# A change to a kernel

A Trainium2 kernel in Tile. Each change is traced through the code before it is run; then its result is given, and at the end why.

## The inputs

From the reference program:

~~~python
D_MODEL = 1024
BATCH = 1
SEQ = 1024
DEPTH = 2
HEAD_DIM = 64
ATTN_HEADS = 8
ATTN_KV_HEADS = 2
ATTN_GROUP = ATTN_HEADS // ATTN_KV_HEADS
WINDOW = 128
ATTN_BLOCK = 128
ROPE_THETA = 10000.0
RET_HEADS = 4
RET_DK = 64
RET_DV = 64
RET_CHUNK = 128
GLA_HEADS = 4
GLA_DK = 32
GLA_DV = 64
GLA_CHUNK = 64
GLA_GATE_RANK = 16
GLA_GATE_NORMALIZER = 16.0
EPS = 1e-6
ATTN_W = ATTN_HEADS * HEAD_DIM
RET_W = RET_HEADS * RET_DV
GLA_W = GLA_HEADS * GLA_DV
D_MIX = ATTN_W + RET_W + GLA_W
IN_SIZES = (
    ATTN_HEADS * HEAD_DIM, ATTN_KV_HEADS * HEAD_DIM, ATTN_KV_HEADS * HEAD_DIM, ATTN_W,
    RET_HEADS * RET_DK, RET_HEADS * RET_DK, RET_HEADS * RET_DV, RET_W,
    GLA_HEADS * GLA_DK, GLA_HEADS * GLA_DK, GLA_HEADS * GLA_DV, GLA_W,
    GLA_GATE_RANK,
)
D_IN = sum(IN_SIZES)
IN_SPLITS = [int(s) for s in np.cumsum(IN_SIZES)[:-1]]
kernel_name = "hymba_style_swa_retention_gla_hybrid"
_drawn_inputs = setup_inputs
def setup_inputs(seed: int = 0) -> dict:
    key = jax.random.key(seed)
    ks = jax.random.split(key, 16)
    f32 = jnp.float32
    x = jax.random.normal(ks[0], (BATCH, SEQ, D_MODEL), f32)
    c = jax.random.normal(ks[1], (BATCH, D_MODEL), f32)
    positions = jnp.broadcast_to(jnp.arange(SEQ, dtype=jnp.int32)[None, :], (BATCH, SEQ))
    w_mod = jax.random.normal(ks[2], (DEPTH, D_MODEL, 3 * D_MODEL), f32) * (0.5 * D_MODEL ** -0.5)
    b_mod = jax.random.normal(ks[3], (DEPTH, 3 * D_MODEL), f32) * 0.01
    pre_norm_gain = 1.0 + 0.02 * jax.random.normal(ks[4], (DEPTH, D_MODEL), f32)
    post_norm_gain = 1.0 + 0.02 * jax.random.normal(ks[5], (DEPTH, D_MODEL), f32)
    w_in = jax.random.normal(ks[6], (DEPTH, D_MODEL, D_IN), f32) * (D_MODEL ** -0.5)
    attn_sinks = 0.5 * jax.random.normal(ks[7], (DEPTH, ATTN_HEADS), f32)
    gla_gate_w = jax.random.normal(ks[8], (DEPTH, GLA_GATE_RANK, GLA_HEADS * GLA_DK), f32) * (GLA_GATE_RANK ** -0.5)
    gla_gate_b = 0.01 * jax.random.normal(ks[9], (DEPTH, GLA_HEADS * GLA_DK), f32)
    gla_norm_gain = 1.0 + 0.02 * jax.random.normal(ks[10], (DEPTH, GLA_DV), f32)
    w_out = jax.random.normal(ks[11], (DEPTH, D_MIX, D_MODEL), f32) * (D_MIX ** -0.5)
    return {"x": x, "c": c, "positions": positions, "w_mod": w_mod, "b_mod": b_mod,
            "pre_norm_gain": pre_norm_gain, "post_norm_gain": post_norm_gain, "w_in": w_in,
            "attn_sinks": attn_sinks, "gla_gate_w": gla_gate_w, "gla_gate_b": gla_gate_b,
            "gla_norm_gain": gla_norm_gain, "w_out": w_out}
def setup_inputs(seed=0):
    import zlib
    import numpy as np
    out = dict(_drawn_inputs(seed))
    spreads = {}
    factors = {'b_mod': 2.88,
     'pre_norm_gain': 3.588,
     'post_norm_gain': 6.445,
     'attn_sinks': 22.73,
     'gla_gate_b': 8.0,
     'gla_norm_gain': 8.0}
    for name, (base, spread) in spreads.items():
        noise = np.random.default_rng([zlib.crc32(name.encode()), seed]).standard_normal(out[name].shape)
        drawn = base * np.exp(spread * noise) if base else spread * noise
        out[name] = __import__('jax').numpy.asarray(drawn.astype(out[name].dtype))
    for name, factor in factors.items():
        out[name] = (out[name] * factor).astype(out[name].dtype)
    return out
~~~

## The kernel

This version passes the check below. Parts that the changes do not touch are left out, as marked.

~~~python
import math
from contextlib import ExitStack
import numpy as np
import concourse.bass as bass
import concourse.tile as tile
from concourse import bass_utils, mybir
from concourse._compat import with_exitstack
F32 = mybir.dt.float32
F32R = mybir.dt.float32r
I32 = mybir.dt.int32
AF = mybir.ActivationFunctionType
ALU = mybir.AluOpType
AX = mybir.AxisListType
P = 128
D = 1024
S = 1024
DEPTH = 2
NT = S // P
NP_ = NT // 2
KT = D // P
# ... lines 21 to 37 left out
SLOT = KT * 512
WIDE = KT * 544
# ... lines 40 to 43 left out
TOK = ((1, 2, 3, 4), (3, 4, 0, 1))
PLACE = []
for _t, _w in zip(TOK, (0, 2)):
    PLACE.append(dict(gg=_w, rg=5, rq=6, rk=_w, rv=5, gqk=6, gv=_w, kv=5, aq0=6, aq1=_w, ag0=5, ag1=_w,
                      o0=_t[0], o1=_t[1], o2=5, o3=6))
LOG_CLAMP = -24.0
def host_constants():
    f = np.float32
    c = {}
    c["ident"] = np.eye(P, dtype=f)
    i = np.arange(P)
    rope = np.power(f(10000.0), -np.arange(0, 64, 2, dtype=f) / f(64))
    ret = f(1.0) / np.power(f(10000.0), np.arange(32, dtype=f) / f(31))
    freq = np.concatenate([rope, ret]).astype(f)
    c["freq"] = np.broadcast_to(freq, (P, 64)).copy()
    c["causal"] = (i[:, None] <= i[None, :]).astype(f)
    c["mask2"] = ((i[:, None] <= i[None, :]) & (i[:, None] // 32 == i[None, :] // 32)).astype(np.int32)
    c["curmask"] = (i[:, None] >= i[None, :]).astype(np.int32)
    gam = 1.0 - 2.0 ** (-5.0 - np.arange(4, dtype=np.float64))
# ... lines 63 to 65 left out
    cdt = np.zeros((P, 2), f)
# ... lines 67 to 69 left out
    c["ones"] = np.ones((P, 4), f)
    r = np.ones((P, 256), f)
    r[:, ::32] = 0.0
    c["rmask"] = r
    c["hmask"] = (i[:, None] // 32 == np.arange(4)[None, :]).astype(f)
    return c
CONSTS = host_constants()
CNAMES = list(CONSTS)
@with_exitstack
# ... lines 79 to 85 stand in the diff
    bp = ctx.enter_context(tc.tile_pool(name="big", bufs=1))
    gp = ctx.enter_context(tc.tile_pool(name="work", bufs=2))
    ps = ctx.enter_context(tc.tile_pool(name="psum", bufs=3, space=bass.MemoryType.PSUM))
    dr = ctx.enter_context(tc.tile_pool(name="dram", bufs=1, space=bass.MemoryType.DRAM))
    uid = [0]
    def nm(s):
        uid[0] += 1
        return f"{s}_{uid[0]}"
    def mod_stage():
        return gp.tile([P, 512], F32, tag="sm8", name=nm("ms"), bufs=BMOD)
    def t2(dt=F32):
        return gp.tile([P, 512], dt, tag="t2", name=nm("t2"), bufs=B2)
    def t1(dt=F32):
        return gp.tile([P, 256], dt, tag="t1", name=nm("t1"), bufs=B1)
    def stage():
        return gp.tile([P, 512], F32, tag="st", name=nm("st"), bufs=BST)
    def small(w, dt=F32):
        return gp.tile([P, w], dt, tag="sm", name=nm("sm"), bufs=BS)
    def scores(name):
        t = gp.tile([P, 528], F32, tag="smx", name=nm(name), bufs=SMB)
        return t[:, 0:516].rearrange("p (h q) -> p h q", h=4)
    def mm():
        return ps.tile([P, 512], F32, tag="mm", name=nm("mm"), bufs=MMB)
    def aux(dt=F32):
# ... lines 110 to 116 stand in the diff
    def both(x, y):
        return bass.AP(x.tensor, x.offset, [x.ap[0], (y.offset - x.offset, 2), (1, 256)])
    def eng(k):
        return G if EN[k] == "G" else V
    def copy(k, dst, src):
        if EN[k] == "A":
            A.activation(dst, src, AF.Copy)
        else:
            V.tensor_copy(dst, src)
    def dma(k, dst, src):
        {"S": nc.sync, "A": A, "P": G}[EN[k]].dma_start(dst, src)
    def h4(ap):
        return ap.rearrange("p (h q) -> p h q", h=4)
    clk = [0.0]
    jobs = []
    flags = {}
    def mult(dst, lhsT, rhs, start, stop, cost=None):
        T.matmul(dst, lhsT, rhs, start=start, stop=stop)
        if cost is not None:
            clk[0] += cost
            return
        n = 1
        for d in rhs.shape[1:]:
            n *= d
        c = n / 2400.0
        if rhs.dtype == F32R:
            c = max(c, 0.107 if lhsT.shape[-1] > 64 else 0.055)
        else:
            c = max(4 * c, 0.21 if n > 2 else 0.03)
        clk[0] += c
    def transp(dst, src, idn):
        T.transpose(dst, src, idn)
        clk[0] += 0.056 if src.dtype == F32R else 0.109
    def lat(key, l):
        return L[key + "@1"] if l and key + "@1" in L else L[key]
    def job(gen):
        jobs.append([clk[0], None, gen])
    def flag(name, lat=0.0):
        flags[name] = clk[0] + lat
    def ready(j):
        need = j[1]
        if need is not None and need not in flags:
# ... lines 159 to 170 left out
    def pump():
        moved = True
        while moved:
            moved = False
            for j in list(jobs):
                r = ready(j)
                if r is not None and r <= clk[0]:
                    step(j)
                    moved = True
                    break
    def await_flag(name):
        while name not in flags or flags[name] > clk[0]:
# ... lines 183 to 197 left out
    ident = cload("ident", eng=A)
    ones = cload("ones", eng=A)
    allones = ones[:, 0:1].to_broadcast((P, P))
    pos_i = gp.tile([8, P], I32, tag="t1", name="posi", bufs=B1)
    A.dma_start(pos_i, pos_in.rearrange("o (t p) -> (o t) p", p=P))
    freq = cload("freq", eng=A)
    c_act = cp.tile([P, 8], F32, name="c_act")
    th0 = small(8)
    A.activation(th0, c_nat, AF.Tanh, scale=0.5)
# ... lines 207 to 211 left out
    mixS = dr.tile([NT, P, 2, KT, P], F32, name="mixS")
    mixF = dr.tile([NT, P, KT, P], F32, name="mixF")
    aoS = dr.tile([NT, P, 4, P], F32, name="aoS")
    sgS = dr.tile([NT, P, 256], F32, name="sgS")
    srS = dr.tile([NT, P, 256], F32, name="srS")
# ... lines 217 to 219 left out
    modc = {}
    modg = {}
    def mod_rows(l, j, eng=nc.sync):
        rows = t1()[0:16, 0:P]
        eng.dma_start(rows[0:8, :], b_mod[l:l + 1, j * D:(j + 1) * D].rearrange("o (k p) -> (o k) p", p=P))
        eng.dma_start(rows[8:16, :], pre_g[l:l + 1, :].rearrange("o (k p) -> (o k) p", p=P))
        return rows
    def mod_rows_t(rows, pool=aux):
        pr = pool()
        transp(pr[:, 0:16], rows, ident[0:16, 0:16])
        rc = small(16)
        V.tensor_copy(rc, pr[:, 0:16])
        return rc
    def mod_cols(l, j, hh, pm, rc):
        res = modc[(l, j)]
        ks = slice(4 * hh, 4 * hh + 4)
        if j == 0:
            V.tensor_tensor(res[:, ks], pm[:, 0:4], rc[:, ks], ALU.add)
        else:
            col = small(4)
            V.tensor_tensor(col, pm[:, 0:4], rc[:, ks], ALU.add)
# ... lines 241 to 291 stand in the diff
            rows = mod_rows(l, j)
            yield lat("mod1", l)
            rc = mod_rows_t(rows)
        else:
            res = cp.tile([P, D], F32, name=nm("modg"), tag="modg")
            modg[l] = res
        for hh in range(2):
            c0 = j * D + 512 * hh
            acc = gp.tile([P, 512], F32, tag="acc", name=nm("acc"), bufs=1)
            if j == 2:
                G.memset(acc, 0.0)
                nc.sync.dma_start(acc[0:1, :], b_mod[l:l + 1, c0:c0 + 512])
            for k in range(KT):
                wt = mod_stage()
                dma("lwm", wt, w_mod[l, j, hh, :, k, :])
                if k == 0 and j < 2:
                    V.tensor_scalar(acc, wt, c_act[:, k:k + 1], None, ALU.mult)
                else:
                    V.scalar_tensor_tensor(acc, wt, c_act[:, k:k + 1], acc, ALU.mult, ALU.add)
                yield lat("mod2", l)
            yield lat("mod3", l)
            pm = aux()
            if j < 2:
                for b in range(4):
                    mult(pm[:, b:b + 1], acc[:, b * P:(b + 1) * P], ones[:, 0:1], True, True)
                mod_cols(l, j, hh, pm, rc)
                if j == 0:
                    flag(("modh", l, hh), lat("mod4", l))
            else:
                mult(pm, allones, acc, True, True)
                gain = mod_stage()
                nc.sync.dma_start(gain, post_g[l:l + 1, 512 * hh:512 * hh + 512].to_broadcast((P, 512)))
                V.tensor_tensor(res[:, 512 * hh:512 * hh + 512], pm, gain, ALU.mult)
            yield lat("mod5", l)
        flag(("mod", l, j), lat("mod6", l))
    def mod_all(l, js, after=None):
        if after is not None:
            yield (0.0, after)
        for j in js:
            yield from mod_third(l, j)
    sincos = cp.tile([P, NT, 2, 64], F32, name="sincos")
    TWO_PI = 2.0 * math.pi
    def cw_consts(scale):
        rest = TWO_PI
        cs = []
        for _ in range(4):
# ... lines 338 to 340 left out
            cs.append(v)
            rest -= v
        return [v * scale for v in cs]
    MAGIC = 1.5 * 2.0 ** 23
    posr = gp.tile([8, P], F32, tag="t1", name="posr", bufs=B1)
    V.tensor_copy(posr, pos_i)
    pposf = aux()
    transp(pposf[:, 0:8], posr, ident[0:8, 0:8])
    posf = small(8)
    V.tensor_copy(posf, pposf[:, 0:8])
    def tables():
# ... lines 352 to 360 stand in the diff
        V.tensor_scalar(nn, nn, MAGIC, None, ALU.subtract)
        yield
        for cv in cw_consts(4096.0):
            V.scalar_tensor_tensor(ang, nn, -cv, ang, ALU.mult, ALU.add)
            yield
        V.tensor_scalar(n2, ang, 1.0 / TWO_PI, MAGIC, ALU.mult, ALU.add)
        yield
        V.tensor_scalar(n2, n2, MAGIC, None, ALU.subtract)
        yield
        for i, cv in enumerate(cw_consts(1.0)):
            V.scalar_tensor_tensor(red, n2, -cv, red if i else ang, ALU.mult, ALU.add)
            yield
        V.tensor_scalar(red, red, PIF, -PIF, ALU.min, ALU.max)
        yield
        rv = red.rearrange("p (t k) -> p t k", t=NT)
        sn, cs = sincos[:, :, 0, :], sincos[:, :, 1, :]
        A.activation(cs, rv, AF.Sin, scale=0.5)
        A.activation(sn, rv, AF.Sin)
        V.scalar_tensor_tensor(cs, cs, -2.0, cs, ALU.mult, ALU.mult)
        yield
        V.tensor_scalar(cs, cs, 1.0, None, ALU.add)
    def tables_T():
        tbs = []
        for i in range(2):
            yield L["tt1"] if i == 0 else L["tt2"]
            pt = aux()
            for t in range(4):
                transp(pt[:, t * P:(t + 1) * P], sincos[:, 4 * i + t].rearrange("p s k -> p (s k)"), ident)
            tb = t2()
            A.activation(tb, pt, AF.Copy, scale=0.125)
            ts = slice(512 * i, 512 * i + 512)
            nc.sync.dma_start(tabS[:, :, :, ts].rearrange("s c k n -> (s c k) n"), tb)
            tbs.append(tb)
        yield L["tt3"]
        for b in range(4):
            nc.sync.dma_start(tab[32 * b:32 * b + 32], tabS[:, 1].rearrange("s k n -> k s n"))
        flag("tab", L["tt6"])
        for i in range(2):
            for h in range(4):
                yield L["tt4"]
                for j in range(2):
                    nc.sync.dma_start(tabA[h, :, j, 512 * i:512 * i + 512], tbs[i][64 * j:64 * j + 32])
    gnc = cp.tile([P, DEPTH], F32, name="gnc")
# ... lines 404 to 406 left out
    def convert():
        conv, st = flying.pop(0)
        conv(*st)
    def loader(l):
        while queue or flying:
            if queue:
                n, issue, conv = queue.pop(0)
                while flying and sum(len(s) for _, s in flying) + n > LAG + 1:
                    convert()
                flying.append((conv, issue()))
                yield lat("ld1", l)
            else:
                convert()
                yield lat("ld2", l)
        loading[0] = False
    loading = [False]
    def drain():
        while queue:
            n, issue, conv = queue.pop(0)
            while flying and sum(len(s) for _, s in flying) + n > LAG + 1:
                convert()
            flying.append((conv, issue()))
        while flying:
            convert()
    def request(l, n, issue, conv):
        queue.append((n, issue, conv))
        if not loading[0]:
            loading[0] = True
            job(loader(l))
# ... lines 436 to 441 stand in the diff
        src = w_out[l] if name[0] == "o" else w_in[l]
        wt = unit(l, name)
        sv = src[ORDER[name]]
        def issue(kc):
            st = stage().rearrange("p (k n) -> p k n", k=2)
            dma("lw", st, sv[:, 2 * kc:2 * kc + 2, :])
            return (st,)
        def conv(kc, st):
            hi, lo = (wt[:, a, 2 * kc:2 * kc + 2, 0:256] for a in range(2))
            if name[0] == "o" and kc == 3:
                A.activation(hi, st, AF.Copy, scale=gnc[:, l:l + 1])
                V.scalar_tensor_tensor(lo, st, gnc[:, l:l + 1], f(hi), ALU.mult, ALU.subtract)
            else:
                if first == 0:
                    A.activation(hi, st, AF.Copy)
                elif first == 1:
                    V.tensor_copy(hi, st)
                else:
                    copy(f"whi{kc}", hi, st)
# ... lines 461 to 478 stand in the diff
        return arenas[n][:, o:o + KT * 512].rearrange("p (a k n) -> p a k n", a=2, k=4)
    def sw_load(k, i, j):
        st = stage()
        dma("lw", st, w_last[j, 4 * i + k])
        return st
    def sw_split(name, k, st, key):
        w = sw(name)
        copy("sh" + key, w[:, 0, k], st)
        eng("sl" + key).tensor_tensor(w[:, 1, k], st, f(w[:, 0, k]), ALU.subtract)
    def sw_diff(dst, i, k, x, y):
        if i and k > 1:
            V.scalar_tensor_tensor(dst, x, gnc[:, DEPTH - 1:DEPTH], y, ALU.mult, ALU.subtract)
        else:
            eng("sd").tensor_tensor(dst, x, y, ALU.subtract)
    def sw_first(name):
        def conv(k, x, y=None):
            if y is not None:
                sw_diff(x, 0, k, x, y)
            if name[0] == "W" and name[1] == "1" and k > 1:
                w, g = sw(name), gnc[:, DEPTH - 1:DEPTH]
                A.activation(w[:, 0, k], x, AF.Copy, scale=g)
                V.scalar_tensor_tensor(w[:, 1, k], x, g, f(w[:, 0, k]), ALU.mult, ALU.subtract)
            else:
                sw_split(name, k, x, f"w{k}")
            if k == 3:
                flag(("sw", name))
        for k in range(4):
            if name == "T1":
                request(DEPTH - 1, 2, lambda k=k: (sw_load(k, 0, 1), sw_load(k, 0, 0)), lambda *s, k=k: conv(k, *s))
# ... lines 508 to 525 left out
    def accum(dst, lhs_of, rhs_of, ks=range(KT)):
        q = 0
        for a, b in PASSES:
            for k in ks:
                mult(dst, lhs_of(a, k), rhs_of(b, k), q == 0 and ks[0] == 0, q == 3 * len(ks) - 1 and ks[-1] == KT - 1)
                q += 1
                if q % (CHUNK if len(dst.shape) == 2 else CHUNK // 2 + 1) == 0:
                    pump()
    def project(dst, l, t, w, n=256, ks=range(KT)):
        if ks[-1] == KT - 1:
            await_flag(("hT", l, t))
        c = slice((t % 2) * P, (t % 2) * P + P)
        h = hT[(l, t // 2)]
        accum(dst, lambda a, k: h[:, a, k, c], lambda b, k: w[:, b, k, 0:n], ks)
    def project_T(pm, l, hf, w, c):
        h0, h1 = hT[(l, 2 * hf)], hT[(l, 2 * hf + 1)]
        accum(pm.rearrange("p (s n) -> p s n", s=2), lambda a, k: w[:, a, k, c:c + P],
              lambda b, k: both(h0[:, b, k, :], h1[:, b, k, :]))
    def project_P(pm, l, p, w, c):
        h = hT[(l, p)]
        accum(pm, lambda a, k: w[:, a, k, c:c + P], lambda b, k: h[:, b, k, 0:256])
    def rstd_of(ss, w, scale, eps):
        r = small(w)
        if isinstance(eps, float):
            V.tensor_scalar(r, ss, scale, eps, ALU.mult, ALU.add)
        else:
            V.scalar_tensor_tensor(r, ss, scale, eps, ALU.mult, ALU.add)
        G.tensor_tensor(r, r, mhalf[:, :w], ALU.pow)
        return r
    def rstd2(ss):
        sst = small(1)
# ... lines 557 to 667 stand in the diff
    rmask = cload("rmask")
    hmask = cload("hmask")
    reps = cload("reps")
    vdec = cload("vdec")
# ... lines 672 to 679 stand in the diff
        gat.append(gp.tile([P, NT * P], F32R, tag="kT1", name=nm("gaT"), bufs=1)[:, 0:512])
        G.memset(f(gat[-1]), 1.0)
# ... lines 682 to 685 left out
    def gla_tiles():
        for b in range(2):
            z_ = mix_tile(F32).rearrange("p a k q -> p (a k q)")
# ... lines 689 to 696 left out
    sinkn = small(16)
    nc.sync.dma_start(sinkn, sinks.rearrange("(o a) b -> o (a b)", o=1).to_broadcast((P, 16)))
    for l in range(DEPTH):
# ... lines 700 to 702 left out
    gwf = t1()
    G.memset(gwf, 0.0)
    for l in range(DEPTH):
        c = slice(P * l, P * l + P)
# ... lines 707 to 725 left out
    def new_kv():
        kv.clear()
        kv["kT"] = [gp.tile([P, NT * P], F32R, tag=f"kT{a}", name=nm("kT"), bufs=1) for a in range(2)]
# ... lines 729 to 771 left out
        for hf in range(2):
# ... lines 773 to 803 left out
        mx = small(4)
        V.tensor_reduce(mx, sm, AX.X, ALU.max, negate=True)
# ... lines 806 to 862 left out
    def silu2(pg):
        th = t1()
        A.activation(th, pg, AF.Tanh, scale=0.5)
        sg = t1()
        V.scalar_tensor_tensor(sg, th, 1.0, pg, ALU.add, ALU.mult)
        return sg
    def gla_logits(l, t, pg, pa):
        ga = small(16)
        A.activation(ga, pa, AF.Copy)
        g3 = gp.tile([P, 3, 16], F32R, tag="ga", name=nm("ga"), bufs=6)
        G.tensor_copy(g3[:, 0:3:2], ga.unsqueeze(1).to_broadcast((P, 2, 16)))
        G.tensor_tensor(g3[:, 1], ga, f(g3[:, 0]), ALU.subtract)
        dma("ssg", sgS[t], silu2(pg))
        yield lat("gz1", l)
        if t >= 4:
            yield (0.0, ("z", l, 0))
        pt = aux()
        transp(pt[0:48, 0:P], f(g3).rearrange("p a n -> p (a n)"), ident)
        A.activation(gat[l][0:48, (t % 4) * P:(t % 4 + 1) * P], pt[0:48, 0:P], AF.Copy)
        flag(("ga", l, t), lat("gz2", l))
    las = {}
    def gla_log(l, i):
        for t in range(4 * i, 4 * i + 4):
            yield (0.0, ("ga", l, t))
        z = aux()
        mult(z, gwt[:, l, :], gat[l], True, True)
        flag(("z", l, i))
        e, la = t2(), t2()
        A.activation(e, z, AF.Abs)
        V.tensor_scalar(la, z, 0.0, None, ALU.min)
        A.activation(e, e, AF.Exp, scale=-1.0)
        A.activation(e, e, AF.Ln, bias=1.0)
        V.tensor_tensor(la, la, e, ALU.subtract)
        V.tensor_scalar(la, la, 1.0 / 16.0, None, ALU.mult)
        las[(l, i)] = la
        flag(("la", l, i), lat("gl1", l))
# ... lines 899 to 925 left out
        g = gp.tile([P, 2, 25], F32, tag="gs", name=nm("gs"), bufs=2)
# ... lines 927 to 940 left out
    def gla_core(l, p, qk, vs):
# ... lines 942 to 949 left out
        q1, k1 = a1[:, 0:256], a1[:, 256:512]
# ... lines 951 to 1013 left out
        pm = mm()
# ... lines 1015 to 1029 left out
            rqT[0] = gp.tile([P, NT * P], F32, tag=f"kT{p // 2}", name=nm("rq"), bufs=1)
# ... lines 1031 to 1039 left out
    def ret_core(l, t, q, k, v):
# ... lines 1041 to 1082 left out
        sg = t1()
# ... lines 1084 to 1086 left out
        pm = mm()
# ... lines 1088 to 1090 left out
        A.activation(yg, pm, AF.Square, accum_out=ss[:, nh:nh + 1])
# ... lines 1092 to 1117 left out
    def finish(l, t, ss, yg, r=None):
        r = rstd2(ss) if r is None else r
        xt = [t2(), t2()]
        for j in range(2):
            sl = slice(512 * j, 512 * j + 512)
            dma("lx", xt[j], x_in[0, t * P:(t + 1) * P, sl] if l == 0 else xs[t, :, sl])
            V.scalar_tensor_tensor(xt[j], yg[j], r, xt[j], ALU.mult, ALU.add)
            dma("sx", out[0, t * P:(t + 1) * P, sl] if l == DEPTH - 1 else xs[t, :, sl], xt[j])
        yield lat("fin1", l)
        if l + 1 < DEPTH:
            yield from pre(l + 1, t, xt)
# ... lines 1129 to 1152 left out
    class Pair:
# ... lines 1154 to 1176 left out
            hl = [gp.tile([P, 512], F32R, tag="st", name=nm("a22"), bufs=BST).rearrange("p (k q) -> p k q", k=4)
                  for _ in range(2)]
# ... lines 1179 to 1181 left out
        def early(self):
# ... lines 1183 to 1185 left out
        def late(self):
# ... lines 1187 to 1194 left out
    def last_output(l, load_mix):
# ... lines 1196 to 1203 left out
        def summed(yg, bank, s, ss, nh, c=slice(0, 512)):
# ... lines 1205 to 1245 left out
        for p in range(PLAIN // 2, NP_):
# ... lines 1247 to 1275 left out
            if nxt:
                job(finish(l, e, ss[e][:, 0:2], yg[e]))
                pump()
            pm = mm()
# ... lines 1280 to 1282 left out
            if nxt:
                nxt.late()
                pump()
                pm = mm()
                prod(pm, a22, "T4")
                summed(yg[o][0], pm, s1, ss[o][:, 0:1], 0)
                job(finish(l, o, ss[o][:, 0:2], yg[o]))
                pump()
                continue
            pump()
            re = rstd2(ss[e][:, 0:2])
            h0, h1 = slice(0, 256), slice(256, 512)
            y, s = yg[o][0], ss[o]
            pm = mm()
# ... lines 1297 to 1299 left out
            pm = mm()
            prod(pm[:, h1], a22, "T4", c=h1)
            add(y[:, h1], pm[:, h1], s1[:, h1])
            A.activation(stage()[:, h1], y[:, h1], AF.Square, accum_out=s[:, 2:3])
            r = rstd2(s[:, 0:3:2])
            V.tensor_tensor(y[:, h1], y[:, h1], gcol[0][:, h1], ALU.mult)
# ... lines 1306 to 1322 stand in the diff
                pg = mm()
                if name == "gg":
                    project(pg[:, 0:272], l, t, w, 272)
                    job(gla_logits(l, t, pg[:, 0:256], pg[:, 256:272]))
                else:
                    project(pg[:, 0:256], l, t, w)
                    dma("ssr", srS[t], silu2(pg[:, 0:256]))
                pump()
            if p == NP_ - 1:
# ... lines 1332 to 1345 stand in the diff
        for p in range(NP_):
            job(gla_decays(l, p))
        G.memset(stR, 0.0)
        await_flag("tab")
        for p in range(NP_):
            last = p == NP_ - 1
            q = ret_q(l, p, used(l, "rq"))
            pump()
            if last:
                load(l, "gqk")
            ks = {}
            for name in ("rk", "rv"):
                w = used(l, name)
                for tt in range(2):
                    t = 2 * p + tt
                    pm = mm()
                    project(pm[:, 0:256], l, t, w)
                    src = pm[:, 0:256]
                    if name == "rv":
                        v = t1()
                        V.tensor_tensor(h4(v), h4(src), vdec.unsqueeze(2).to_broadcast((P, 4, 64)), ALU.mult)
                        job(ret_core(l, t, q, ks[tt], v))
                    else:
                        ks[tt] = ret_k(t, src)
                    pump()
                if last:
                    load(l, {"rk": "gv", "rv": "kv"}[name])
# ... lines 1373 to 1422 left out
        mx = {}
        def rows(d, hf, *i):
            return d[(slice(4 * hf, 4 * hf + 4), slice(None)) + i].rearrange("t p q -> p t q")
        def gate(g, hf, kk, pm):
# ... lines 1427 to 1439 left out
            ts = slice(0, 4)
            if l == DEPTH - 1:
# ... lines 1442 to 1444 left out
                ts = slice(0, min(t0 + 1, 4)) if t0 else slice(0, 4, 2)
# ... lines 1446 to 1451 left out
        for hf in range(2):
# ... lines 1453 to 1460 left out
        for hf in range(2):
# ... lines 1462 to 1472 left out
            if not hf:
# ... lines 1474 to 1476 left out
                else:
                    load(l, "o0")
                    load(l, "o1")
        if l == DEPTH - 1:
            last_output(l, load_mix)
            return
        mx[0] = load_mix(l, 0)
        await_flag(("mod", l, 2))
        for t in range(NT - 2):
            mx[t + 1] = load_mix(l, t + 1)
            ss = small(2)
            yg = [t2(), t2()]
            for nh in range(2):
                y_half(l, t, nh, mx[t], ss, yg[nh])
            job(finish(l, t, ss, yg))
            pump()
        hold = {}
        for t in range(NT - 2, NT):
            if t + 1 < NT:
                mx[t + 1] = load_mix(l, t + 1)
            hold[t] = (mx[t], small(2), [t2(), t2()])
            y_half(l, t, 0, hold[t][0], hold[t][1], hold[t][2][0])
        load(l + 1, "gg")
        for t in range(NT - 2, NT):
            r = None
            if t == NT - 1:
                r = y_last(l, hold[t][0], hold[t][1], hold[t][2][1])
            else:
                y_half(l, t, 1, hold[t][0], hold[t][1], hold[t][2][1])
            job(finish(l, t, hold[t][1], hold[t][2], r))
# ... lines 1507 to 1512 stand in the diff
        clk[0] = max(clk[0], min(r for r in map(ready, jobs) if r is not None))
        pump()
B2, B1, BS, BST, MMB, SMB, BMOD = 10, 8, 11, 5, 3, 3, 3
EN = {"shw0": "V", "shw1": "A", "shw2": "A", "shw3": "A", "slw0": "V", "slw1": "G", "slw2": "V", "slw3": "G", "sht2": "A", "sht3": "A", "sht4": "A", "slt2": "V", "slt3": "G", "slt4": "G", "sd": "V", "mh0": "A", "mh1": "A", "mh2": "A", "mh3": "A", "mf": "A", "ms0": "V", "ms1": "V", "ms2": "V", "ms3": "V", "yg0": "V", "yg1": "V", "ml0": "V", "ml1": "V", "ml2": "V", "ml3": "V", "mod0": "A", "mod1": "V", "qst": "S", "smh": "A", "sml": "S", "sm0": "S", "sm1": "S", "lao": "S", "sao": "S", "lmix": "S", "ssg": "S", "lsg": "S", "ssr": "S", "lsr": "S", "lx": "S", "sx": "A", "lw": "S", "lwm": "S", "whi0": "V", "whi1": "A", "whi2": "A", "whi3": "A", "wlo0": "V", "wlo1": "V", "wlo2": "V", "wlo3": "G", "xn0": "V", "xn1": "V", "hlo0": "V", "hlo1": "V", "rot0": "V", "rot1": "V", "rdec": "V", "kslo": "V", "qslo": "V", "vlo": "G", "kT": "A", "qT": "A", "sprev": "A", "pn": "G", "pf0": "A", "aoc": "A", "hng": "V", "mh": "A", "gso": "V", "mg": "V", "mgl": "V", "rT": "A", "rv": "A", "gv": "A", "gk": "A", "ak0": "V", "ak1": "V", "ak2": "V", "ak3": "V", "kd0": "G", "kd1": "G", "kd2": "G", "kx1": "G", "kx2": "G", "kx3": "V", "kx4": "V", "qb": "G", "stx": "V"}
L = {"tt6": 3.0, "sw1": 0.45, "ld1": 1.34, "ld2": 1.2, "ld1@1": 1.35, "ld2@1": 1.31, "swW00": 0.0, "swT1": 0.0, "swW11": 0.34, "swW10": 0.4, "tt1": 7.12, "tt2": 1.62, "tt3": 0.84, "tt4": 1.15, "tb1": 12.59, "tb2": 0.89, "rq1": 6.5, "pf3": 11.64, "pf1": 6.18, "pf2": 5.11, "mod1": 4.6, "mod2": 3.86, "mod3": 12.15, "mod4": 6.79, "mod5": 3.18, "mod6": 9.21, "pre1": 7.44, "kv1": 3.56, "kv2": 5.4, "aq1": 6.0, "aq7": 6.12, "ag1": 6.23, "aq2": 2.4, "aq6": 5.2, "aq3": 10.48, "aq4": 7.36, "aq5": 4.92, "hn1": 8.56, "hn2": 2.85, "gz1": 10.94, "gz2": 9.73, "gl1": 2.76, "gd3": 16.72, "gc1": 0.81, "gc2": 1.64, "gc3": 1.94, "gc4": 1.17, "gc6": 1.32, "gc5": 1.06, "rc1": 0.8, "rc2": 2.64, "rc3": 5.87, "rc4": 4.72, "fin1": 6.58, "lay1": 1.0, "gc4@1": 1.09, "mod2@1": 4.0, "mod3@1": 15.1, "mod5@1": 3.36, "mod6@1": 4.11, "pre1@1": 7.83, "kv1@1": 3.37, "kv2@1": 5.28, "aq1@1": 4.66, "aq7@1": 5.28, "ag1@1": 7.05, "aq2@1": 0.82, "aq6@1": 6.35, "aq3@1": 11.11, "aq4@1": 5.23, "aq5@1": 5.22, "hn1@1": 7.81, "hn2@1": 2.85, "gz1@1": 13.93, "gz2@1": 10.64, "gl1@1": 4.6, "gd3@1": 15.9, "gc1@1": 0.31, "gc2@1": 1.94, "gc3@1": 1.33, "gc6@1": 0.86, "gc5@1": 0.94, "rc1@1": 0.0, "rc2@1": 0.87, "rc3@1": 2.72, "rc4@1": 2.98, "fin1@1": 4.28, "lay1@1": 1.54}
CHUNK = 7
LAG = 2
# ... lines 1520 to 1526 stand in the diff
    arrays, ins, cst = {}, {}, {}
    heads = np.arange(512).reshape(2, 4, 64).transpose(1, 0, 2).reshape(-1)
    icols, orows = np.arange(D_IN), np.arange(D)
    icols[AG:AG + 512], orows[0:512] = AG + heads, heads
    icols[AQ:AQ + 512] = AQ + np.arange(512).reshape(2, 2, 2, 2, 32).transpose(1, 3, 0, 2, 4).reshape(-1)
    inputs = dict(inputs)
    w_in = np.asarray(inputs["w_in"])[:, :, icols]
    w_out = np.asarray(inputs["w_out"])[:, orows, :]
    def blocks(a, starts, n):
        return np.stack([a[:, :, c:c + n].reshape(-1, KT, P, n).transpose(0, 2, 1, 3) for c in starts], 1)
    inputs["w_in"] = blocks(w_in, [c for _, c in UNITS[:NIN]], 256)
# ... lines 1538 to 1543 stand in the diff
        arrays[f"in_{name}_dram"] = a
        ins[name] = nc.dram_tensor(f"in_{name}_dram", a.shape, mybir.dt.from_np(a.dtype), kind="ExternalInput").ap()
    for name in CNAMES:
        a = np.ascontiguousarray(CONSTS[name])
        arrays[f"cst_{name}_dram"] = a
        cst[name] = nc.dram_tensor(f"cst_{name}_dram", a.shape, mybir.dt.from_np(a.dtype), kind="ExternalInput").ap()
    out = nc.dram_tensor("out_0_dram", (1, S, D), F32, kind="ExternalOutput").ap()
    with tile.TileContext(nc) as tc:
        with tc.manual_schedule(engines={mybir.EngineType.PE}):
            trunk(tc, ins, cst, out)
    r = bass_utils.run_bass_kernel_spmd(nc, [arrays], core_ids=[0])
    return r.results[0]["out_0_dram"]
~~~

## The check

Each version is built for the chip and then run in the instruction-level simulator with its race detector on. The run must end, and the outputs must be finite and agree with the reference within bounds. A version can fail by a data race, a semaphore race, a deadlock, NaN or inf, wrong values, a read of memory that it has not written, or a refusal by the build. The simulator fills memory that was never written with NaN and refuses most reads of bytes that still belong to an earlier tile. Tile gives a tile its slot at its first write; tiles of one tag take their slots in the order in which the code first writes them, while other ready work may be reordered; a deadlock over slots is found when the kernel is built. The race detector takes semaphore waits and drains, with what follows from them, as order. Queue order serves between TensorE's matmuls and transposes, except in the row-tile case below; on another engine it does not order a compute instruction's write after an earlier compute instruction's read, whatever the distance. It also counts as data races, when nothing orders them, two engines on one PSUM bank and 32-partition quadrant, reads included; two matmuls from different row tiles of one tiling mode into one bank and quadrant; and two Pool instructions in which different Q7 cores both read or both write the same 16 partitions, the cores being counted from each operand's start partition. A wait on an engine's compute instruction covers its earlier compute instructions. Most reads of SBUF or PSUM bytes last written under another tensor's name are refused, padding included.

## Change 1, to the kernel above

~~~diff
--- before.py
+++ after.py
@@ -79,7 +79,7 @@
 def trunk(ctx: ExitStack, tc: tile.TileContext, ins, cst, out):
     nc = tc.nc
     V, A, G, T = nc.vector, nc.scalar, nc.gpsimd, nc.tensor
-    x_in, c_in, pos_in, w_mod, b_mod, pre_g, post_g, w_in, sinks, gw_in, gb_in, gn_in, w_out, w_ga, w_last = [
+    x_in, c_in, pos_in, w_mod, b_mod, pre_g, post_g, w_in, sinks, gw_in, gb_in, gn_in, w_out, w_ga, w_last, w_m0 = [
         ins[n] for n in _INS
     ]
     cp = ctx.enter_context(tc.tile_pool(name="const", bufs=1))
@@ -110,7 +110,7 @@
         return ps.tile([P, 512], dt, tag="aux", name=nm("aux"), bufs=8 - MMB)
     def f(ap):
         return ap.bitcast(F32)
-    arenas = [bp.tile([P, 2 * WIDE + SLOT], F32R, name="arena0")]
+    arenas = [bp.tile([P, 2 * WIDE + SLOT], F32R, name="arena0"), bp.tile([P, 4 * SLOT], F32R, name="arena1")]
     def place(i):
         n, o, w = PLACES[i]
         return arenas[n][:, o:o + 2 * KT * w].rearrange("p (a k n) -> p a k n", a=2, k=KT)
@@ -241,51 +241,6 @@
             V.scalar_tensor_tensor(res[:, ks], col, 1.0, rc[:, 8 + 4 * hh:12 + 4 * hh], ALU.add, ALU.mult)
     def mod_tile(l, j):
         modc[(l, j)] = cp.tile([P, KT], F32, name=nm(f"mod{j}"), tag=f"mod{j}")
-    def mod_first(rws, between):
-        for j in range(2):
-            mod_tile(0, j)
-        rc = []
-        shift, gain = modc[(0, 0)], modc[(0, 1)]
-        def finish(hh, row, acc):
-            pc = mm()
-            for b in range(4):
-                mult(pc[:, 4 + b:5 + b], acc[:, b * P:(b + 1) * P], ones[:, 0:1], True, True)
-            for b in range(4):
-                mult(pc[:, b:b + 1], row[0:1, b * P:(b + 1) * P], ones[0:1, 0:1], True, True)
-            ks = slice(4 * hh, 4 * hh + 4)
-            col = small(4)
-            V.tensor_tensor(col, pc[:, 4:8], rc[1][:, ks], ALU.add)
-            V.scalar_tensor_tensor(gain[:, ks], col, 1.0, rc[1][:, 8 + 4 * hh:12 + 4 * hh], ALU.add, ALU.mult)
-            V.tensor_tensor(shift[:, ks], pc[:, 0:4], rc[0][:, ks], ALU.add)
-            flag(("modh", 0, hh), 0.0)
-        late = None
-        for hh in range(2):
-            wm = [wp.tile([P, KT, 512], F32, name=nm("wm")) for _ in range(2)]
-            acc = t2()
-            row = gp.tile([1, 512], F32, tag="acc", name=nm("row"), bufs=1)
-            pm = mm()
-            for k0, k1 in ((0, 2), (2, 4), (4, 6), (6, 7), (7, 8)):
-                for j in range(2):
-                    nc.sync.dma_start(wm[j][:, k0:k1, :], w_mod[0, j, hh, :, k0:k1, :])
-            between(hh, -1)
-            for k in range(KT):
-                if k == 0:
-                    V.tensor_scalar(acc, wm[1][:, k], c_act[:, k:k + 1], None, ALU.mult)
-                else:
-                    mark[2] = V.scalar_tensor_tensor(acc, wm[1][:, k], c_act[:, k:k + 1], acc, ALU.mult, ALU.add)
-                mult(pm[0:1, :], c_act[:, k:k + 1], wm[0][:, k], k == 0, k == KT - 1)
-                if hh == 0 and k == 3:
-                    rc.extend(mod_rows_t(r_) for r_ in rws)
-                if late is not None and k == FIN:
-                    pump()
-                    finish(0, *late)
-                    pump()
-                between(hh, k)
-            A.activation(row, pm[0:1, :], AF.Copy)
-            if hh == 0:
-                late = (row, acc)
-        finish(1, row, acc)
-        pump()
     def mod_third(l, j):
         if j < 2:
             mod_tile(l, j)
@@ -352,9 +307,8 @@
         PIF = float(np.nextafter(np.float32(math.pi), np.float32(0)))
         tmp = mix_tile(F32).rearrange("p a k q -> p (a k q)").rearrange("p (i n) -> p i n", i=4)
         ang, nn, n2, red = (tmp[:, i] for i in range(4))
-        with tc.issue_after(mark[3].ins):
-            V.tensor_tensor(ang.rearrange("p (t k) -> p t k", t=NT), posf.unsqueeze(2).to_broadcast((P, NT, 64)),
-                            freq.unsqueeze(1).to_broadcast((P, NT, 64)), ALU.mult)
+        V.tensor_tensor(ang.rearrange("p (t k) -> p t k", t=NT), posf.unsqueeze(2).to_broadcast((P, NT, 64)),
+                        freq.unsqueeze(1).to_broadcast((P, NT, 64)), ALU.mult)
         yield
         V.tensor_scalar(nn, ang, 1.0 / (TWO_PI * 4096.0), MAGIC, ALU.mult, ALU.add)
         yield
@@ -436,6 +390,13 @@
     def used(l, name):
         await_flag(("w", l, name))
         return unit(l, name)
+    def low_gate(l, wt, eng_):
+        gt = wt[:, :, :, 256:272]
+        st = t1()
+        sg = st[:, 0:128].rearrange("p (k n) -> p k n", k=KT)
+        eng_.dma_start(sg, w_ga[l])
+        A.activation(gt[:, 0], sg, AF.Copy)
+        V.tensor_tensor(gt[:, 1], sg, f(gt[:, 0]), ALU.subtract)
     def load(l, name, first=None):
         if l >= DEPTH:
             return
@@ -461,18 +422,13 @@
                 e = G if first == 0 or name[0] == "o" and kc == 2 else eng(f"wlo{kc}")
                 e.tensor_tensor(lo, st, f(hi), ALU.subtract)
             if kc == 3:
-                if name == "gg":
-                    gt = wt[:, :, :, 256:272]
-                    st = t1()
-                    sg = st[:, 0:128].rearrange("p (k n) -> p k n", k=KT)
-                    nc.sync.dma_start(sg, w_ga[l])
-                    A.activation(gt[:, 0], sg, AF.Copy)
-                    V.tensor_tensor(gt[:, 1], sg, f(gt[:, 0]), ALU.subtract)
+                if name == "gg" and first is None:
+                    low_gate(l, wt, nc.sync)
                 flag(("w", l, name))
+        if first is not None:
+            return [lambda kc=kc: conv(kc, *issue(kc)) for kc in range(KT // 2)]
         for kc in range(KT // 2):
-            if first is not None:
-                conv(kc, *issue(kc))
-            else:
+            if True:
                 request(l, 1, lambda kc=kc: issue(kc), lambda st, kc=kc: conv(kc, st))
     def sw(name):
         n, o, _ = PLACES[SW[name]]
@@ -557,111 +513,142 @@
         V.tensor_tensor(sst, ss[:, 0:1], ss[:, 1:2], ALU.add)
         return rstd_of(sst, 1, 1.0 / D, EPS)
     hT = {}
-    mark = [None] * 4
-    eb = []
     def squares(xt, to):
         ss = small(2)
         for j in range(2):
             A.activation(to[j], xt[j], AF.Square, accum_out=ss[:, j:j + 1])
         return ss
-    def pre(l, t, xt, early=False, soon=False):
+    def pre(l, t, xt, xn=None):
         p, tt = divmod(t, 2)
         if tt == 0:
             hT[(l, p)] = place(TOK[l][p])
         h = hT[(l, p)]
-        xn = [t2(), t2()]
-        r = rstd2(squares(xt, xn))
+        junk = [t2(), t2()]
+        r = rstd2(squares(xt, junk))
+        xn = xn or junk
         for j in range(2):
             if EN[f"xn{j}"] == "A":
                 A.activation(xn[j], xt[j], AF.Copy, scale=r)
             else:
                 V.tensor_scalar(xn[j], xt[j], r, None, ALU.mult)
-        yield 0.5 if early else L["pf1"] if soon else lat("pre1", l)
-        at = {}
-        def turn(kt, bank, i):
-            at[kt] = bank[:, i * P:(i + 1) * P]
-            transp(at[kt], xn[kt // 4][:, kt % 4 * P:(kt % 4 + 1) * P], ident)
-        if early:
-            if not eb:
-                eb.extend((aux(), aux()))
-            x = aux()
-            for kt in range(KT):
-                turn(kt, x if kt < 4 else eb[kt // 6], kt if kt < 4 else 2 * t + kt % 2)
-        late = []
+        yield lat("pre1", l)
         for j in range(2):
             yield (0.0, ("modh", l, j))
-            if late:
-                with tc.issue_after(mark[2].ins):
-                    V.tensor_tensor(*late.pop(), ALU.subtract)
-            if not early:
-                x = aux()
-                for k in range(4):
-                    turn(4 * j + k, x, k)
+            x = aux()
+            at = [x[:, i * P:(i + 1) * P] for i in range(4)]
+            for k in range(4):
+                transp(at[k], xn[j][:, k * P:(k + 1) * P], ident)
             hf = t2()
             for k in range(4):
                 kt = 4 * j + k
                 ks = slice(k * P, (k + 1) * P)
                 gain, shift = modc[(l, 1)][:, kt:kt + 1], modc[(l, 0)][:, kt:kt + 1]
-                if kt < 6 if early else EN[f"mod{j}"] == "A":
-                    A.activation(hf[:, ks], at[kt], AF.Identity, scale=gain, bias=shift)
+                if EN[f"mod{j}"] == "A":
+                    A.activation(hf[:, ks], at[k], AF.Identity, scale=gain, bias=shift)
                 else:
-                    mark[3] = V.tensor_scalar(hf[:, ks], at[kt], gain, shift, ALU.mult, ALU.add)
+                    V.tensor_scalar(hf[:, ks], at[k], gain, shift, ALU.mult, ALU.add)
             hv = hf.rearrange("p (k n) -> p k n", k=4)
             hi = h[:, 0, 4 * j:4 * j + 4, tt * P:(tt + 1) * P]
             lo = h[:, 1, 4 * j:4 * j + 4, tt * P:(tt + 1) * P]
-            mark[0] = A.activation(hi, hv, AF.Copy)
-            if early and j == 0:
-                late.append((lo, hv, f(hi)))
-            else:
-                i = (V if early else eng(f"hlo{j}")).tensor_tensor(lo, hv, f(hi), ALU.subtract)
-                if early:
-                    mark[1] = i
+            A.activation(hi, hv, AF.Copy)
+            eng(f"hlo{j}").tensor_tensor(lo, hv, f(hi), ALU.subtract)
         flag(("hT", l, t), 3.0)
     def load_x(t, xt, eng_):
         for j in range(2):
             eng_.dma_start(xt[j], x_in[0, t * P:(t + 1) * P, 512 * j:512 * j + 512])
-    def pre_first(t):
-        xt = [t2(), t2()]
-        load_x(t, xt, nc.sync)
+    def pre_first(t, xt):
         yield L["pf3"] + L["pf2"] * (t - 4)
-        yield from pre(0, t, xt)
+        yield from pre(0, t, xt, xt)
     def mix_tile(dt=F32R):
         return gp.tile([P, 2, KT, P], dt, tag="mx", name=nm("mx"), bufs=2)
-    rws = [mod_rows(0, 0, A), mod_rows(0, 1, A)]
-    xe = {}
-    for t in range(2):
-        xk = gp.tile([P, D], F32, tag=f"kT{t}", name=nm("xk"), bufs=1)
-        xe[t] = [xk[:, 512 * j:512 * j + 512] for j in range(2)]
-        load_x(t, xe[t], A)
-    xm = mix_tile(F32).rearrange("p a k q -> p (a k q)")
-    for t in (2, 3):
-        xe[t] = [xm[:, 1024 * (t - 2) + 512 * j:1024 * (t - 2) + 512 * j + 512] for j in range(2)]
-    def between(hh, k):
-        if hh == 0 and k == -1:
-            load(0, "gg", 0)
-        elif hh == 0 and k == 3:
-            for t in range(2):
-                job(pre(0, t, xe[t], True))
-            pump()
-        elif hh == 0 and k == 5:
-            clk[0] += 0.6
-            pump()
-        elif hh == 1 and k == -1:
-            for t in (2, 3):
-                load_x(t, xe[t], nc.sync)
-    with tc.tile_pool(name="first", bufs=1) as wp:
-        mod_first(rws, between)
-    ap = ctx.enter_context(tc.tile_pool(name="big1", bufs=1))
-    arenas.append(ap.tile([P, 4 * SLOT], F32R, name="arena1"))
-    with tc.issue_after(mark[0].ins), tc.issue_after(mark[3].ins):
-        for t in (2, 3):
-            job(pre(0, t, xe[t], soon=True))
+    def x_pair():
+        xm = mix_tile(F32).rearrange("p a k q -> p (a k q)")
+        return [[xm[:, 1024 * i + 512 * j:1024 * i + 512 * j + 512] for j in range(2)] for i in range(2)]
+    def first_stage():
+        for j in range(2):
+            mod_tile(0, j)
+        shift, gain = modc[(0, 0)], modc[(0, 1)]
+        rws = [mod_rows(0, j, A) for j in range(2)]
+        low_gate(0, place(PLACE[0]["gg"]), A)
+        xk = [gp.tile([P, D], F32, tag=f"kT{t}", name=nm("xk"), bufs=1) for t in range(2)]
+        xe = [[x[:, 512 * j:512 * j + 512] for j in range(2)] for x in xk] + x_pair()
+        for t in range(4):
+            load_x(t, xe[t], A if t < 2 else nc.sync)
+        wm = f(arenas[1]).rearrange("p (b k n) -> p b k n", b=KT, k=KT)
+        gg = load(0, "gg", 0)
+        sin = tables()
+        rc = [mod_rows_t(r_) for r_ in rws]
+        base = small(8)
+        V.tensor_scalar(base, rc[1][:, 0:8], 1.0, None, ALU.add)
+        sel = small(1)
+        V.tensor_reduce(sel, ident[:, 0:97:32], AX.X, ALU.add)
+        for t in range(4):
+            r = rstd2(squares(xe[t], [t2(), t2()]))
+            for j in range(2):
+                V.tensor_scalar(xe[t][j], xe[t][j], r, None, ALU.mult)
+        acc = [aux() for _ in range(4)]
+        pm = aux()
+        w = place(PLACE[0]["gg"])
+        for p in range(2):
+            hT[(0, p)] = place(TOK[0][p])
+        def products(b, ts):
+            for t in ts:
+                h = hT[(0, t // 2)]
+                c = slice((t % 2) * P, (t % 2) * P + P)
+                for i, (x, y) in enumerate(((0, 0), (0, 1), (1, 0))):
+                    mult(acc[t][:, 0:272], h[:, x, b, c], w[:, y, b, 0:272], b == 0 and i == 0, b == KT - 1 and i == 2)
+        for b in range(KT):
+            wb = wm[:, (b + 4) % KT]
+            for i in range(2):
+                nc.sync.dma_start(wb[:, 4 * i:4 * i + 4], w_m0[b, :, 4 * i:4 * i + 4].rearrange("p k j n -> p k (j n)"))
+            if b in (0, 2, 4, 5):
+                gg.pop(0)()
+            at = mm()
+            for t in range(4):
+                transp(at[:, t * P:(t + 1) * P], xe[t][b // 4][:, b % 4 * P:b % 4 * P + P], ident)
+            for k in range(KT):
+                g = k % 4
+                mult(pm[32 * g:32 * g + 32, 0:256], c_act[:, k:k + 1].to_broadcast((P, 32)), wb[:, k], k < 4, k > 3, 0.11)
+            row = t1()
+            A.activation(row, pm[:, 0:256], AF.Copy)
+            if b:
+                products(b - 1, (0, 1))
+            c0 = 256 + 2 * b
+            for j in range(2):
+                mult(pm[:, c0 + j:c0 + j + 1], row[:, j * P:(j + 1) * P], sel, True, True)
+            V.scalar_tensor_tensor(gain[:, b:b + 1], pm[:, c0 + 1:c0 + 2], base[:, b:b + 1], rc[1][:, 8 + b:9 + b],
+                                   ALU.add, ALU.mult)
+            V.tensor_tensor(shift[:, b:b + 1], pm[:, c0:c0 + 1], rc[0][:, b:b + 1], ALU.add)
+            hf = t2()
+            A.activation(hf, at, AF.Identity, scale=gain[:, b:b + 1], bias=shift[:, b:b + 1])
+            hv = hf.rearrange("p (s n) -> p s n", s=2)
+            hi, lo = (both(hT[(0, 0)][:, a, b, 0:256], hT[(0, 1)][:, a, b, 0:256]) for a in range(2))
+            A.activation(hi, hv, AF.Copy)
+            V.tensor_tensor(lo, hv, f(hi), ALU.subtract)
+            if b:
+                products(b - 1, (2, 3))
+            for _ in range(3):
+                next(sin, None)
+        for _ in sin:
+            pass
+        rg = load(0, "rg", 1)
+        rg.pop(0)()
+        products(KT - 1, range(4))
+        while rg:
+            rg.pop(0)()
+        for j in range(2):
+            flag(("modh", 0, j))
+        flag("tables", 2.0)
+        for t in range(4):
+            flag(("hT", 0, t))
+            job(gla_logits(0, t, acc[t][:, 0:256], acc[t][:, 256:272]))
+        job(gla_log(0, 0))
+        job(tables_T())
+    def late_x():
+        for t, xt in zip(range(4, NT), x_pair() + x_pair()):
+            load_x(t, xt, nc.sync)
+            job(pre_first(t, xt))
         pump()
-    with tc.issue_after(mark[0].ins), tc.issue_after(mark[1].ins):
-        load(0, "rg", 1)
-    for t in range(4, NT):
-        job(pre_first(t))
-    pump()
     causal = cload("causal")
     mask2 = cload("mask2", I32)
     curmask = cload("curmask", I32)
@@ -672,8 +659,7 @@
     cdt = cload("cdt")
     for r in range(2):
         nc.sync.dma_start(gnc[64 * r:64 * r + 64], gn_in.rearrange("l k -> k l"))
-    with tc.issue_after(mark[3].ins):
-        V.tensor_scalar(gnc, gnc, 0.5, None, ALU.mult)
+    V.tensor_scalar(gnc, gnc, 0.5, None, ALU.mult)
     kv = {}
     gat = []
     def new_ga():
@@ -1306,17 +1292,9 @@
             job(finish(l, e, None, yg[e], re))
             job(finish(l, o, None, yg[o], r))
             pump()
-    def table_job():
-        yield L["tb1"]
-        for _ in tables():
-            yield L["tb2"]
-        flag("tables", 2.0)
-        yield from tables_T()
-    gates_done = [0] * DEPTH
     def layer(l):
-        if l == 0:
-            job(table_job())
-        new_ga()
+        if l:
+            new_ga()
         def do_gates(name, p):
             w = used(l, name)
             for t in (2 * p, 2 * p + 1):
@@ -1332,14 +1310,16 @@
                 load(l, "rk" if name == "gg" else "rv")
             if name == "gg" and p % 2:
                 job(gla_log(l, p // 2))
-        for n in ((1, 1, 1, 1), (3, 1))[l]:
-            p0 = gates_done[l]
-            for name in ("gg", "rg"):
-                for p in range(p0, p0 + n):
-                    do_gates(name, p)
-            if l == 0 and p0 == 0:
-                load(l, "rq")
-            gates_done[l] += n
+        if l == 0:
+            for name, p in (("rg", 0), ("rg", 1), ("gg", 2), ("rg", 2), ("gg", 3), ("rg", 3)):
+                do_gates(name, p)
+                if name == "rg" and p == 0:
+                    load(l, "rq")
+        else:
+            for ps_ in ((0, 1, 2), (3,)):
+                for name in ("gg", "rg"):
+                    for p in ps_:
+                        do_gates(name, p)
         job(mod_all(l, (2,)))
         if l + 1 < DEPTH:
             job(mod_all(l + 1, (1, 0), ("mod", l, 2)))
@@ -1507,6 +1487,9 @@
             pump()
         load(l + 1, "rg")
         load(l + 1, "rq")
+    new_ga()
+    first_stage()
+    late_x()
     for l in range(DEPTH):
         layer(l)
     while jobs:
@@ -1520,7 +1503,7 @@
 VDB = 8
 FIN = 1
 _INS = ["x", "c", "positions", "w_mod", "b_mod", "pre_norm_gain", "post_norm_gain", "w_in", "attn_sinks",
-        "gla_gate_w", "gla_gate_b", "gla_norm_gain", "w_out", "w_ga", "w_last"]
+        "gla_gate_w", "gla_gate_b", "gla_norm_gain", "w_out", "w_ga", "w_last", "w_m0"]
 def kernel(**inputs):
     import concourse.bacc as _bacc
     nc = _bacc.Bacc("TRN2", target_bir_lowering=False, num_devices=1, dynamic_dma_scratch_size=1024)
@@ -1538,6 +1521,7 @@
     inputs["w_ga"] = blocks(w_in, [GA], 16)[:, 0]
     inputs["w_out"] = blocks(w_out, [c for _, c in UNITS[NIN:]], 256)[:DEPTH - 1]
     inputs["w_last"] = w_out[DEPTH - 1].reshape(KT, P, 2, 512).transpose(2, 0, 1, 3)
+    inputs["w_m0"] = np.asarray(inputs["w_mod"])[0, :, :2 * D].reshape(P, KT, 2, KT, P).transpose(3, 0, 1, 2, 4)
     inputs["w_mod"] = np.asarray(inputs["w_mod"]).reshape(DEPTH, P, KT, 3, 2, 512).transpose(0, 3, 4, 1, 2, 5)
     for name in _INS:
         a = np.ascontiguousarray(inputs[name])
~~~

### Trace

1. Hunks, in order.
- `trunk` takes a new input `w_m0`.
- `arenas` gets `arena1` (4 * SLOT, F32R) from the start.
- `mod_first` is removed, with its "first" pool and its `acc`-tag row.
- `tables` loses an `issue_after`.
- `low_gate` is split out of `load`. `load` with `first` now returns closures.
- `pre` loses its early branch and takes `xn`.
- `first_stage` is new: tags kT0, kT1, mx, t1, t2, sm, five `aux` banks, `mm` banks, arena1 as `wm`.
- `late_x` is new: two mx tiles.
- The `gnc` scaling loses an `issue_after`.
- `table_job` and `gates_done` go. `layer` calls `new_ga` only for l > 0, and its gate order changes.
- `new_ga()`, `first_stage()`, `late_x()` now precede the layers.
- `_INS` and the host array `w_m0` are added.

2. Space. SLOT = 8 * 512 = 4096 elements, so arena1 is 16384 fp32, 64 KiB per partition. The removed pool held four `wm` tiles of 8 * 512 * 4 bytes = 16 KiB, also 64 KiB, and arena1 took its room afterwards. The total does not grow.

3. Does `w_m0` carry the right weights? The host reshapes the first 2D columns to (p, k, j, b, n) and transposes to (b, p, k, j, n). Input row is p*8 + k, the split that `w_mod` keeps with its own `reshape(DEPTH, P, KT, ...)`, and column is j*1024 + b*128 + n. Each DMA fills `wb[:, 4i:4i+4]`, 4 by 256 per partition, from `(j n)` = 256. The shapes agree.

4. Does `wm` overwrite live `hT`? `wm[:, (b + 4) % KT]` spans 2048 elements: b = 0 takes arena1 from 8192, b = 3 from 14336, b = 4 from 0, b = 7 from 6144. All of arena1 is used. `hT[(0, 0)]` and `hT[(0, 1)]` are places 1 and 2. The `PLACES` table is left out. In the passing code, however, `pre(0, 0..1)` called `place(TOK[0][0])` while `arenas` held only `arena0`, so place 1 lies there. Place 2 carries layer 1's 272-wide `gg`, and arena0 is the one holding the two WIDE regions. On that evidence neither aliases `wm`, and `both` has one tensor under both views.

5. Column tiles in `pm`. For k = 0..3, `mult(pm[32*g:32*g+32, 0:256], ..., k < 4, k > 3)` starts quadrants 0..3; k = 4..7 accumulate in the same quadrants. The Trainium skill (PSUM — Partial Sum Buffer) says a `first_mm` matmul clears bits over its bank and the quadrants it writes, so the four groups do not disturb each other. All use K = 128, hence no differing row tiles.

`sel` sums identity columns 0, 32, 64, 96, giving 1 at those four partitions. `row` holds each quadrant's partial sum on all its 32 partitions, so `row.T @ sel` adds the four partials once each. The column matmuls clear bits only after `row` was read, since they take `row` as an operand. At b = 7, `c0` = 270, columns 270 and 271, within 512.

6. Values. `base` = 1 + bias, so gain = (product + base) * pre gain; shift = product + bias. `xe` is scaled in place before its transposes. `products(b - 1)` follows the write of block b - 1 in the previous trip; the last block is done by `products(KT - 1, range(4))`. Three passes (0,0), (0,1), (1,0) start at b = 0, i = 0 and stop at b = 7, i = 2. Arithmetic closes.

7. PSUM slots. `aux` has 8 - 3 = 5 buffers: four `acc` and one `pm`. `mod_rows_t` uses `aux` before those are written, and its copies free them. No `aux` call is traced inside the loop: the `gg` closures and `tables` call none, and no `pump` runs there. Each queued `gla_logits` reads its `acc` before its own `pt = aux()`. `tables_T` yields 7.12 first. No slot cycle is visible here.

8. Tag mx, 2 buffers. `first_stage` takes one through `x_pair` and one through `tables`, whose generator is exhausted before the function ends. `late_x` takes two more; their loads wait on reads already traced. `pre_first` later reads them in its own jobs, and nothing shown on the PE needs another mx tile before then. Where `gla_tiles` is called is left out.

9. Tag kT1, 1 buffer: who writes it first? The main sequence is now `new_ga()`, then `first_stage()`. `new_ga` executes `gat.append(gp.tile([P, NT * P], F32R, tag="kT1", name=nm("gaT"), bufs=1)[:, 0:512])` and `G.memset(f(gat[-1]), 1.0)`. That memset is a first write, so the gate tile holds the only kT1 slot. Then `first_stage` makes `xk = [gp.tile([P, D], F32, tag=f"kT{t}", ...) for t in range(2)]`; for t = 1 the tag is kT1 again. `load_x(1, xe[1], A)` is that tile's first write and must wait until `gat[0]` is released.

10. When can `gat[0]` be released? A release depends on all accessors of the tile. Those include `A.activation(gat[l][0:48, ...])` in `gla_logits` and `mult(z, gwt[:, l, :], gat[l], True, True)` in `gla_log`, for i = 0 and again for i = 1. The `gla_logits` jobs for t = 0..3 are created only at the end of `first_stage`, with `acc[t]` as operand.

Each `acc[t]` needs every `products(b, ...)`, and at b = 0 the loop already issues `transp(at[:, t * P:(t + 1) * P], xe[t][...], ident)` for t = 1, reading `xk[1]`. PE runs under `manual_schedule`, so those transposes precede the `gla_log` matmuls in its queue.

The chain is: load of `xk[1]` waits for release of `gat[0]`; release waits for the `gla_log` matmuls; these stand behind transposes of `xe[1]`; these wait for the load.

11. Could reordering break the cycle? First writes of one tag keep code order, memset before load, and bufs=1 gives no second slot. The old code wrote `xk` first and called `new_ga()` only inside `layer(0)`, after the early reads were traced. The left-out lines after the memset cannot undo the slot already taken, since the later accesses to `gat[0]` are printed.

12. Remaining places. `layer(0)` skips `new_ga`, so `gat[0]` stays the list's first entry. The gate order covers rg 0..3 and gg 2..3, with gg 0..1 done in `first_stage`. `late_x` pumps after `gat` exists. Nothing else fails ahead of step 10.

13. Weighing: the cycle on kT1 holds on every schedule and arises over slots, which is found at build. No other fault stood up. The forecast is a deadlock.

Verdict before the run: it deadlocks (chance of passing: 4 in 100).

### Result

The version deadlocked.

~~~text
DeadlockException: Deadlock detected!
Tile acc_309_1957 (needed by I-1958, InstMemset from kernel.py::257) is waiting for a slot of tag 'acc' of pool 'work' (bufs=1); all of that tag's slots are held by acc_201_1258.
Tile gs_490_2927 (needed by I-2928, InstMemset from kernel.py::913) is waiting for a slot of tag 'gs' of pool 'work' (bufs=2); all of that tag's slots are held by gs_209_1280, gs_440_2645.
Tile xk_14_162 (needed by I-166, InstDMACopy from kernel.py::558) is waiting for a slot of tag 'kT1' of pool 'work' (bufs=1); all of that tag's slots are held by gaT_7_147.
Tile smx_741_4360 (needed by I-4361, InstTensorCopy from kernel.py::766) is waiting for a slot of tag 'smx' of pool 'work' (bufs=3); all of that tag's slots are held by smx_693_4113, smx_709_4196, smx_720_4269.
Tile mx_81_585 (needed by I-590, InstDMACopy from kernel.py::558) is waiting for a slot of tag 'mx' of pool 'work' (bufs=2); all of that tag's slots are held by mx_15_163, mx_80_584.
Tile st_108_726 (needed by I-727, InstDMACopy from kernel.py::127) is waiting for a slot of tag 'st' of pool 'work' (bufs=5); all of that tag's slots are held by st_105_702, st_76_556, st_77_572, st_78_576, st_79_580.
Tile ms_331_2077 (needed by I-2078, InstDMACopy from kernel.py::127) is waiting for a slot of tag 'sm8' of pool 'work' (bufs=3); all of that tag's slots are held by ms_305_1915, ms_310_1960, ms_321_2020.
If the tiles on a line above must be live at the same time, raise bufs= for their tag or give some of them another tag.
  line 1535, in kernel: with tile.TileContext(nc) as tc:
~~~

## Trying a fix

Steps 9 to 11 found this fault: the message shows `xk_14_162`, needed by the DMA I-166, waiting for tag `kT1` (`bufs=1`), held by `gaT_7_147`. A repair must write `xk` first while still supplying `gat[0]` before `late_x` pumps the gate jobs.

~~~diff
--- before.py
+++ after.py
@@ -1488,6 +1488,6 @@
         load(l + 1, "rg")
         load(l + 1, "rq")
+    first_stage()
     new_ga()
-    first_stage()
     late_x()
     for l in range(DEPTH):
~~~

Every transpose of `xe[1]` is traced before the gate memset, so `xk[1]` can be released without a `gla_log` matmul. `first_stage` only queues `gla_logits` and `gla_log`; no printed line of it pumps, and `gat[0]` exists at the first pump. No slot is added. The other waits in the message look like followers. The risk is a fault behind this one, in the mx, st or aux slots or in values, which the build never reached. Chance of passing: 82 in 100.

The patched version was refused by the build.

~~~text
DOES NOT COMPILE: [INTERNAL_ERROR] [NCC_INLA001] Unhandled exception with message: === BIR verification failed ===
Reason: Instruction output is consumed by FP32r matmult I-635 but is not rounded to FP32r
Instruction: I-235
Opcode: DMACopy
Instruction Source: (DMACopy: I-235)Source Kernel "kernel:"File "kernel.py",line 603
Output index: 0
Argument AP:
Access Pattern: [[16384,128],[1,1024]]
Offset: 8192
Memory Location: {arena1_72}@SB<0,75776>(128x65536)#Internal DebugInfo: <arena1_72||[128, 16384]>
[cut]
~~~

### A second try, on top of the first

The first fault is gone: the slots resolve and a refusal by the back end, hidden before, shows. I-235 is a DMA at offset 8192 of `arena1_72`, 1024 elements per partition. That is the first `w_m0` load: b = 0 gives `wb` = `wm[:, 4]`, and 4 * 2048 = 8192. `wm` is `f(arenas[1])`, so the DMA writes plain fp32 under the name `arena1`, and FP32r matmul I-635 reads that tensor; likely it is a gate product on `rg` at place 5. `load(0, "rg", 1)` rewrites the place with rounded values, but the refusal still counts the DMA as a producer. The change's reuse of `arena1` set it off. A repair can give `wm` an fp32 tensor of its own. Space for both is not shown to exist, so its pool closes before `arena1` opens, as in the passing kernel.

~~~diff
--- before.py
+++ after.py
@@ -111,5 +111,5 @@
     def f(ap):
         return ap.bitcast(F32)
-    arenas = [bp.tile([P, 2 * WIDE + SLOT], F32R, name="arena0"), bp.tile([P, 4 * SLOT], F32R, name="arena1")]
+    arenas = [bp.tile([P, 2 * WIDE + SLOT], F32R, name="arena0")]
     def place(i):
         n, o, w = PLACES[i]
@@ -575,5 +575,7 @@
         for t in range(4):
             load_x(t, xe[t], A if t < 2 else nc.sync)
-        wm = f(arenas[1]).rearrange("p (b k n) -> p b k n", b=KT, k=KT)
+        fs = ExitStack()
+        wp = fs.enter_context(tc.tile_pool(name="first", bufs=1))
+        wm = wp.tile([P, KT, KT, 256], F32, name=nm("wm"))
         gg = load(0, "gg", 0)
         sin = tables()
@@ -632,4 +634,7 @@
         for _ in sin:
             pass
+        fs.close()
+        ap = ctx.enter_context(tc.tile_pool(name="big1", bufs=1))
+        arenas.append(ap.tile([P, 4 * SLOT], F32R, name="arena1"))
         rg = load(0, "rg", 1)
         rg.pop(0)()
~~~

`wm` holds 8 * 8 * 256 = 16384 fp32, 64 KiB per partition, the size of `arena1`, and the two follow each other in the same room. Only fp32 matmuls read `wm`. Places 0, 1 and 2, used before the pool closes, should lie in `arena0`; a wrong guess there would raise an index error. First writes to `arena1` wait for the last uses of `wm`. Races and values have not been checked yet and remain the main risk. Chance of passing: 82 in 100.

The patched version passed the check.

The run confirms slot order, build, races and values together; the patched version was not run on a chip. The swap cures the cycle. The `arena1` edits meet the back end's rule on tensors and leave the arithmetic unchanged. They give up `arena1` from the start and, with it, an overlap: its first writes now wait for the last use of all of `wm`, where the `(b + 4) % KT` order freed its upper half early. "must write `xk` first" is too strong: another tag for either tile would break the cycle too. `rg=5` is printed in `PLACE`. Where each place lies was inferred, because `PLACES` is left out: place 5 at the bytes of I-235, and places 0 to 2 in `arena0`. That I-635 is a gate product on `rg` also stays an inference, since the message does not name the matmul's source line.

## Why change 1 failed

A slot is given at first write, in code order within a tag, as the check's text says. Before the change `new_ga()` stood inside `layer`, after the first reads of `xk` were traced, so the gate tile followed `xk` in the slot.

The first try met another rule, in the back end's refusal: here a plain fp32 DMA from a kernel input (`w_m0`) that counts as a producer of what an FP32r matmul reads is refused as not rounded. If I-635 is the `rg` product, the rounding writes that follow the DMA do not help. The rule does not cover every write through an fp32 view: `G.memset(f(gat[-1]), 1.0)` writes the gate tile, which a matmul reads as F32R, and that passes. The runs do not show whether a DMA to another part of the same tensor would be refused. Before the change the early weights had fp32 tiles of their own in a pool that closed before `arena1` opened, so the two shared room but no tensor.

On a chip. The build stops while the instructions are being ordered, so no program exists and nothing reaches a chip.

The trace in hindsight. Steps 9 and 10 decided it, and both hold; the order claim of step 11 is borne out by the first result. Step 8 left open where `gla_tiles` is called. Step 4 asked only whether `wm` overwrites live `hT`, and inferred its place because `PLACES` is left out; the passing patched version, which opens `arena1` only after the loop, bears the inference out. No step asked whether fp32 loads and FP32r matmuls may share one tensor, so step 12's "Nothing else fails" looked no further than step 10, and step 13's "No other fault stood up" missed the fault that the first try uncovered. The patched version leaves the arithmetic of steps 3, 5 and 6 as it was apart from where `wm` lies, and its values agree with the reference.

To carry over. When a change moves a call that first-writes a tile of a single-buffer tag, list that tag's first writes in the new code order and check that each holder's last access can happen without the tile waiting behind it, with the fixed PE order counted as an edge. When a change reuses an F32R tensor as fp32 scratch, check also who writes the bytes that its FP32r matmuls read: a plain fp32 DMA there can be refused even if a rounding write comes later.
